# A change to a kernel

A Trainium2 kernel in raw Bass. Each change is traced through the code before it is run; then its result is given, and at the end why.

## The inputs

From the reference program:

~~~python
D_MODEL = 1024
BATCH = 1
SEQ = 1024
DEPTH = 1
D_CONV = D_MODEL
CONV_A_WIDTH = 31
D_RNN = 1536
N_RNN_HEADS = 16
RNN_HEAD_DIM = D_RNN // N_RNN_HEADS
CONV_B_WIDTH = 4
LRU_C = 8.0
D_FF = 4 * D_MODEL
EPS = 1e-6
SPLITS = (D_CONV, D_CONV, D_RNN, D_RNN, D_MODEL, D_MODEL)
D_IN = sum(SPLITS)
CHUNK = 64
GROUP_W = 512
N_GROUPS = 3
D_MIX = N_GROUPS * GROUP_W
H_A = 4
DH_A = GROUP_W // H_A
CONV_K = 4
POOL_WINDOWS = (2, 4, 8, 16)
N_POOL = len(POOL_WINDOWS)
DC_B = GROUP_W // N_POOL
H_C = 4
DH_C = GROUP_W // H_C
N_MEM = 256
_SIZES = (2 * GROUP_W, GROUP_W, GROUP_W, GROUP_W, 2 * H_A, GROUP_W, GROUP_W, GROUP_W, GROUP_W)
N_IN = sum(_SIZES)
_OFFS = tuple(int(v) for v in np.cumsum(_SIZES)[:-1])
_drawn_inputs = setup_inputs
def setup_inputs(seed=0):
    out = dict(first_inputs(seed))
    for name, value in second_inputs(seed + 1).items():
        if name != "x":
            out[name + "_2"] = value
    return out
def setup_inputs(seed=0):
    import zlib
    import numpy as np
    out = dict(_drawn_inputs(seed))
    spreads = {}
    factors = {'g_mix': 4.681,
     'conv_a_b': 3.622,
     'ln_g': 16.255,
     'ln_b': 26.858,
     'b_rg_a': 8.0,
     'b_rg_x': 8.0,
     'g_mlp': 3.041,
     'conv_b_2': 40.015,
     'mem_norm_g_2': 8.0,
     'mlstm_norm_g_2': 4.378,
     'pool_scale_2': 4.824}
    for name, (base, spread) in spreads.items():
        noise = np.random.default_rng([zlib.crc32(name.encode()), seed]).standard_normal(out[name].shape)
        drawn = base * np.exp(spread * noise) if base else spread * noise
        out[name] = __import__('jax').numpy.asarray(drawn.astype(out[name].dtype))
    for name, factor in factors.items():
        out[name] = (out[name] * factor).astype(out[name].dtype)
    return out
~~~

## The kernel

This version passes the check below. Parts that the changes do not touch are left out, as marked.

~~~python
import concourse.bass as bass
from concourse import mybir
from contextlib import ExitStack
F32 = mybir.dt.float32
F32R = mybir.dt.float32r
ALU = mybir.AluOpType
ACT = mybir.ActivationFunctionType
P = 128
HALF = 512
KB = 1024
SEQ = 1024
D = 1024
# ... lines 13 to 22 left out
N_MEM = 256
WINDOWS = (2, 4, 8, 16)
NT = SEQ // P
DT = D // P
BIG = 3.0e38
Z_VA, Z_GA, Z_XB, Z_GB, Z_SA, Z_SB = 0, D, 2 * D, 2 * D + D_RNN, 2 * D + 2 * D_RNN, 3 * D + 2 * D_RNN
Y_QK, Y_V, Y_O, Y_ZA = 0, 2 * GROUP, 3 * GROUP, 4 * GROUP
# ... lines 30 to 39 stand in the diff
NR = D_RNN // P
PAIRS = [(0, 0), (1, 0), (0, 1), (1, 1), (2, 1), (1, 2), (2, 2)]
FC = D_FF // D
NM = N_MEM // P
# ... lines 44 to 46 left out
class Points:
# ... lines 48 to 54 left out
    def up(self, sem, *points, by=1):
        self.count[sem] += by
        for point in points:
            assert not self.rehearsing or point not in self.known, point
            self.known[point] = (sem, self.count[sem])
        return self.sems[sem], by
    def at(self, *point):
        if self.rehearsing and point not in self.known:
            return next(iter(self.sems.values())), 0
        sem, value = self.known[point]
        return self.sems[sem], value
# ... lines 66 to 70 left out
    def wait_ge(self, sem, value):
        if self.past.get(id(sem), 0) < value:
            self.engine.wait_ge(sem, value)
            self.past[id(sem)] = value
# ... lines 75 to 83 left out
        before, self.names[i] = self.names[i], name
        return i, before
def build_program(nc, A, out):
    ctx = ExitStack()
    with ctx:
# ... lines 89 to 96 left out
        def sb(name, where, offset, shape, dt=F32):
            n = 4
            for s in shape[1:]:
                n *= s
            assert region[where] + offset + n <= ends[where], name
            return nc.alloc_sbuf_tensor_at(name, shape, dt, offset=region[where] + offset)
        def pair(name, where, offset, n, width=SEQ):
            return ([sb(f"{name}_hi{i}", where, offset + 8 * width * i, [P, width], F32R) for i in range(n)],
# ... lines 105 to 125 stand in the diff
            row += rows
        C = lambda name, j: par[:, offsets[name] + j:offsets[name] + j + 1]
        CH = lambda name, j: parh[:, offsets[name] + j:offsets[name] + j + 1]
# ... lines 129 to 133 left out
        w_in, w_b_out, w_a_out, w_o = A["w_in"][0], A["w_b_out"][0], A["w_a_out"][0], A["w_o"][0]
        w_1, w_2 = A["w_1"][0], A["w_2"][0]
        w_in2, w_kv, w_out2 = A["w_in_2"][0], A["w_mem_kv_2"][0], A["w_out_2"][0]
# ... lines 137 to 230 left out
        x_t = A["x_t"].rearrange("(j p) t -> p j t", p=P)
# ... lines 232 to 234 left out
        x_total = [sb(f"x_total{half}", "g", 64 * KB + 2048 * half, [P, HALF]) for half in range(2)]
        h = pair("h", "h", 0, DT)
# ... lines 237 to 245 stand in the diff
        def gate_pieces(g, n):
            w = (A["w_rg_a"][0], A["w_rg_x"][0])[n]
            for a, c in PAIRS:
                for q in range(4):
                    r0, r1 = max(q * HEAD, a * P), min((q + 1) * HEAD, (a + 1) * P)
                    c0, c1 = max(q * HEAD, c * P), min((q + 1) * HEAD, (c + 1) * P)
                    if r0 < r1 and c0 < c1:
                        yield (gate_w[n][r0 - a * P:r1 - a * P, PAIRS.index((a, c)), c0 - c * P:c1 - c * P],
# ... lines 254 to 280 left out
        g_final, norm_g = (par[:, offsets[n]:offsets[n] + DT] for n in ("g_final", "norm_g_2"))
# ... lines 282 to 297 left out
        bias = small[:, 80:82]
# ... lines 299 to 317 left out
        D_, K_, M_ = ([sb(f"{name}{n}", "g", o + 4096 * m + 2048 * n, [P, NH, P]) for n in range(2)]
# ... lines 319 to 330 left out
        last_hi, last_lo = (sb(f"last_{n}", "h", 52 * KB + 4096 * m, [P, NH, PAIR], F32R) for m, n in enumerate(("hi", "lo")))
        grow = sb("grow", "h", 60 * KB, [P, D])
        xc_view = xcol[:].rearrange("p (c h) -> p h c", h=NH)
        w_view, a_view = wcol[:].rearrange("p (h c) -> p h c", h=NH), acol[:].rearrange("p (h c) -> p h c", h=NH)
        mp_view = mprev[:].rearrange("p (h c) -> p h c", h=NH)
        part = small[:, 120:120 + 2 * NT].rearrange("p (t c) -> p t c", c=2)
        flat2 = lambda t: t[:].rearrange("p h t -> p (h t)")
        out_rows = out.rearrange("b (t p) d -> p (b t) d", p=P)
        SA_AT_SILU = [(0, 2), (0, 6), (1, 1)]
# ... lines 340 to 346 stand in the diff
        signals = ["pe_done", "act_done", "dve_done", "pool_done", "w_hi_done", "w_lo_done"]
        points = Points({n: ctx.enter_context(nc.semaphore(n)) for n in signals}
                        | {f"{n}_landed": ctx.enter_context(nc.semaphore(f"{n}_landed")) for n in landings})
        up, at, now = points.up, points.at, points.now
        place = {}
        def sync(sp):
            w = Once(sp)
            loaded = [0]
            def landed(name, *point):
                return up(f"{name}_landed", *point, by=16)
            def ahead(k):
                while loaded[0] <= min(k + 1, last_block):
# ... lines 359 to 364 left out
                    for n, ((c0, c1), src) in enumerate(pieces):
                        point = [("raw", i)] if n == len(pieces) - 1 else []
                        sp.dma_start(view[:, :, c0:c1], src).then_inc(*landed(f"raw{i % 2}", *point))
            def load_x(half, j):
                sp.dma_start(x_in[:, j:j + 2, cut(half)], x_t[:, j:j + 2, cut(half)]).then_inc(*landed(f"x{half}_{j}", ("x_in", j, half)))
            def load_gates(g):
                for n in range(2):
                    w.wait_ge(*at("gate_w_clear", n))
                    if g:
                        w.wait_ge(*at("gate", g - 1, 2, n, 1))
                    pieces = list(gate_pieces(g, n))
                    for m, (dst, src) in enumerate(pieces):
                        point = [("gate_w", g, n)] if m == len(pieces) - 1 else []
                        sp.dma_start(dst, src).then_inc(*landed(f"gate{n}", *point))
            sp.dma_start(par[:, 0:DT], A["par"][:, 0:DT]).then_inc(*landed("gain_in", ("g_mix",)))
# ... lines 380 to 392 stand in the diff
                w.wait_ge(*at("uc", j))
                sp.dma_start(uc_dram[j], u_in[j % 2][:, 0:SEQ]).then_inc(*landed(f"spill{j % 2}", ("spilled", j)))
            for g in range(NG):
                load_gates(g)
                if g:
                    spill(2 * g - 2)
                    spill(2 * g - 1)
# ... lines 400 to 405 stand in the diff
            ahead(number["ya", DT - 1] + 3)
            for j in range(DT):
                ahead(number["wo", j] + 2)
                for half in range(2):
# ... lines 410 to 414 left out
                    sp.dma_start(xcols[half][:], x_t[:, j, cut(half)]).then_inc(
# ... lines 416 to 418 left out
            sp.dma_start(mem_in[:], A["mem_2"][0].rearrange("(t p) d -> p t d", p=P)).then_inc(*landed("mem", ("mem_in",)))
            w.wait_ge(*at("cleared"))
            sp.dma_start(gates_raw[:, :, 0:NH], gate_cols(Y_G)).then_inc(*landed("gates"))
            sp.dma_start(gates_raw[:, :, 32:GW], gate_cols(Y_G + NH)).then_inc(*landed("gates", ("gates_in",)))
            sp.dma_start(rcnt[:], A["rcnt"]).then_inc(*landed("rcnt", ("rcnt",)))
            ahead(number["w2", FC - 1, DT - 1] + 2)
            sp.dma_start(bias[0:NH, 0:1], A["b_gates_2"][:, 0:NH].rearrange("l n -> n l")).then_inc(*landed("bias"))
            sp.dma_start(bias[32:32 + NH, 0:1], A["b_gates_2"][:, NH:2 * NH].rearrange("l n -> n l")).then_inc(
# ... lines 427 to 429 left out
            sp.dma_start(rows_dram[0], R(1)).then_inc(*landed("row_out"))
            w.wait_ge(*at("nb_row"))
            sp.dma_start(rows_dram[1], R(4)).then_inc(*landed("row_out"))
            sp.dma_start(mp_dram, mp4).then_inc(*landed("row_out", ("rows_out",)))
# ... lines 434 to 497 left out
        def tensor(pe):
# ... lines 499 to 506 left out
            def three_products(target, left, right, start, point=None, stop=True):
                (lh, ll), (rh, rl) = left, right
                pe.matmul(target, lh, rh, start=start, stop=False, skip_group_check=True)
                pe.matmul(target, lh, rl, start=False, stop=False, skip_group_check=True)
                last = pe.matmul(target, ll, rh, start=False, stop=stop and point is not None, skip_group_check=True)
                if point:
                    last.then_inc(*up("pe_done", *point))
            def block_product(k, name, right, right_name, half, c=0, kt=DT, k0=0, stop=True, used=True):
# ... lines 515 to 518 left out
                for n in range(kt):
                    w.wait_ge(*at(f"{right_name}_lo", k0 + n, half))
                    point = [name] + ([("used", k)] if used else []) if n == kt - 1 else None
                    three_products(b[:], (hi[:, n, cs], lo[:, n, cs]),
# ... lines 523 to 527 left out
            def add_block(key, right, right_name, kt):
                for c in range(2):
                    for half in range(2):
# ... lines 531 to 539 stand in the diff
                b = bank("x_sums", half)
                w.wait_ge(*at("x_total", DT - 1, half))
                for q in range(4):
# ... lines 543 to 549 stand in the diff
                together = [bank(*key, half) for key in keys]
                for n in range(DT):
# ... lines 552 to 554 left out
                    for key, b in zip(keys, together):
# ... lines 556 to 558 left out
                        point = [(*key, half)] + ([("used", k)] if half else []) if n == DT - 1 else None
                        three_products(b[:], (hi[:, n, :], lo[:, n, :]), (h[0][n][:, cut(half)], h[1][n][:, cut(half)]), n == 0, point)
# ... lines 561 to 574 stand in the diff
            x_blocks(FIRST[:2], 0)
            x_blocks(FIRST[2:], 0, x_sums)
# ... lines 577 to 581 left out
            for half in range(2):
                x_blocks([("xb", 0, t) for t in range(1, GT)], half, right_name="h")
            for g in range(NG):
# ... lines 585 to 604 left out
                for c4 in range(4):
                    add_block(("yb", g, c4), vg, f"vg{g}", GT)
            sum_users = ring.names[4:]
# ... lines 608 to 613 stand in the diff
            def var_sum(half):
                w.wait_ge(*at("sq_total", DT - 1, half))
                w.wait_ge(*at("free", *sum_users[2 + half]))
                pe.matmul(sum_banks[half][:], ones_sq[:], sq_total[:, cut(half)], start=True, stop=True).then_inc(
                    *up("pe_done", ("var_sum", half)))
# ... lines 619 to 637 left out
            def x1_sum(half):
                w.wait_ge(*at("square_total", DT - 1, half))
                pe.matmul(sum_banks[half][:], ones_sq[:], squares[half][:], start=True, stop=True, skip_group_check=True).then_inc(
                    *up("pe_done", ("square_sum", half)))
# ... lines 642 to 644 left out
            def stat_sums(half):
                w.wait_ge(*at("square_sums", DT - 1, half))
                for n in range(2):
                    for t in range(half * 4, half * 4 + 4):
                        last = pe.matmul(stat_bank[:, n * NT + t:n * NT + t + 1], square_sum[n][:, t * P:(t + 1) * P], ones[:, 0:1],
                                         start=True, stop=True, skip_group_check=True)
# ... lines 651 to 656 stand in the diff
                    turned = pe.transpose(b[:, q * P:(q + 1) * P], mem_in[:, q % 2, (j + q // 2) * P:(j + q // 2 + 1) * P], ident[:])
                turned.then_inc(*up("pe_done", ("mem_turned", j)))
            def key_block(c):
# ... lines 660 to 662 left out
                for n in range(DT):
                    w.wait_ge(*at("mn_lo", n))
                    three_products(b[:, 0:N_MEM], (hi[:, n, :], lo[:, n, :]), (mn[0][n][:], mn[1][n][:]), n == 0,
# ... lines 666 to 723 left out
            tiles_together([("gates",), ("u", 0)], 0, h3, "h3", lambda: factors(8, 1, "h3_scale", second_scale))
            block_product(number["u", 1], ("u", 1, 0), h3, "h3", 0, used=False)
            tiles_together([("gates",), ("u", 0)], 1, h3, "h3")
# ... lines 727 to 743 left out
            for c in range(NT):
                last = pe.transpose(b[:, c * NH:(c + 1) * NH], row[0][0:NH, c * P:(c + 1) * P], ident[0:NH, 0:NH])
# ... lines 746 to 752 left out
            for g in range(NH):
                for tp in range(NT // 2):
# ... lines 755 to 757 left out
                    for q in range(2):
                        last = pe.matmul(b[:, q * N_MEM:(q + 1) * N_MEM], qc[:, (2 * tp + q) * P:(2 * tp + q + 1) * P], km[:, g, :],
# ... lines 760 to 762 left out
                for tp in range(NT // 2):
                    b = bank("pt", g, tp)
                    w.wait_ge(*at("pr", g, tp))
                    for mt in range(NM):
                        for q in range(2):
                            last = pe.transpose(b[:, (mt * 2 + q) * P:(mt * 2 + q + 1) * P], pr[tp][:, q, mt * P:(mt + 1) * P], ident[:])
# ... lines 769 to 771 left out
                for half in range(2):
# ... lines 773 to 775 left out
                    for mt in range(NM):
                        last = pe.matmul(b[:], vm[:, mt, g * P:(g + 1) * P], pt[:, mt, cut(half)], start=mt == 0, stop=mt == NM - 1)
# ... lines 778 to 782 left out
            def turn_values(g):
                w.wait_ge(*at("v_copy", g, 1))
                for half in range(2):
                    b = bank("v_turn", g, half)
                    for q in range(4):
                        last = pe.transpose(b[:, q * P:(q + 1) * P], work[g % 2][:, (half * 4 + q) * P:(half * 4 + q + 1) * P], ident[:])
# ... lines 789 to 796 left out
            def front(c):
# ... lines 798 to 800 left out
                for g in range(NH):
                    last = pe.matmul(b[:, g * P:(g + 1) * P], k_all[:, g, tok], q_all[:, g, tok], start=True, stop=True)
                last.then_inc(*up("pe_done", ("qk_scores", c)))
                if c < NT - 1:
                    b = bank("k_turn", c)
                    for g in range(NH):
                        last = pe.transpose(b[:, g * P:(g + 1) * P], k_all[:, g, tok], ident[:])
                    last.then_inc(*up("pe_done", ("k_turned", c)))
            def back(c):
# ... lines 810 to 816 left out
                for g in range(NH):
                    gs = slice(g * P, (g + 1) * P)
                    last = pe.matmul(b[:, gs], v_tok[:, c, g, :], D_[n][:, g, :], start=True, stop=c == 0, skip_group_check=True)
                    if c:
                        last = pe.matmul(b[:, gs], state[:, g, :], M_[n][:, g, :], start=False, stop=True, skip_group_check=True)
                last.then_inc(*up("pe_done", ("num", c)))
                b = bank("den", c)
                last = pe.matmul(b[:], ones_sq[:], flat2(D_[n]), start=True, stop=c == 0, skip_group_check=True)
                if c:
                    for g in range(NH):
                        last = pe.matmul(b[:, g * P:(g + 1) * P], nstate[:, g:g + 1].broadcast_to([P, P]), M_[n][:, g, :],
# ... lines 828 to 837 left out
                for g in range(NH):
                    last = pe.matmul(stat_bank[:, g:g + 1], K_[n][:, g, :], ones[:, 0:1], start=True, stop=True)
# ... lines 840 to 845 left out
            def multiply_out(t):
                half, tok, own = t // 4, slice(t * P, (t + 1) * P), slice((t % 2) * P, (t % 2 + 1) * P)
                for m in range(2):
# ... lines 849 to 862 left out
                    for q in range(4):
                        w.wait_ge(*at("y1", 4 * m + q, half))
                        last = pe.matmul(b[:, q * P:(q + 1) * P], y1[4 * m + q][:, tok], ident[:], start=False, stop=q == 3,
# ... lines 866 to 886 left out
        def scalar(act):
# ... lines 888 to 898 left out
            def did(*point):
                return up("act_done", *point)
            def bank(*name):
                return banks[place[name]]
            def split_hi(name, hi, source, scale=1.0):
                act.activation(hi, source, ACT.Copy, scale=scale).then_inc(*did(name))
# ... lines 905 to 939 left out
            def xb_tile(g, t, halves=(0, 1)):
                j = g * GT + t
                for half in halves:
                    w.wait_ge(*(at("scaled", "xb", g, t, half) if ("xb", g, t) in FIRST else at("xb", g, t, half)))
                    w.wait_ge(*(at("xb_conv", j - 1) if j else at("xb_pad")))
                    act.activation(xb_in[:, PAD_B + half * HALF:PAD_B + (half + 1) * HALF], bank("xb", g, t, half)[:], ACT.Identity,
                                   bias=C("b_in", Z_XB // P + j)).then_inc(*did(("xb_in", j, half), ("free", "xb", g, t, half)))
                if 1 in halves:
                    ahead(number["xb", g, t] + 3)
            def gb_tile(g, t, halves=(0, 1)):
                j = g * GT + t
                for half in halves:
# ... lines 952 to 954 left out
                    act.activation(G[t][:, cut(half)], bank("gb", g, t, half)[:], ACT.Identity,
                                   bias=CH("b_in", Z_GB // P + j), scale=0.5).then_inc(*did(("G_in", j, half), ("free", "gb", g, t, half)))
# ... lines 957 to 962 left out
                elif g:
                    w.wait_ge(*at(f"vg{g - 1}_lo", GT - 1, 1))
                act.activation(T1[:], G[t][:], ACT.Square, scale=2.0 * 0.044715 ** 0.5).then_inc(*did(("G_square", j)))
                w.wait_ge(*at("G_cubic", j))
                act.activation(T1[:], T1[:], ACT.Tanh, scale=2.0 * 0.7978845608028654).then_inc(*did(("G_tanh", j)))
            def gate_tile(g, c):
                j = g * GT + c
                for half in range(2):
                    w.wait_ge(*at("gate", g, c, 0, half))
                    if c == 0:
                        w.wait_ge(*at("gelu", g * GT + GT - 1))
                    else:
                        w.wait_ge(*at(f"vg{g}_lo", c - 1, 1))
                    act.activation(T1[:, cut(half)], bank("gate", g, c, 0, half)[:], ACT.Tanh, bias=CH("b_rg_a", j), scale=0.5).then_inc(
                        *did(("r_tanh", j, half)))
                for half in range(2):
                    w.wait_ge(*at("gate", g, c, 1, half))
                    if j:
                        w.wait_ge(*at("scan", j - 1))
                    act.activation(T3[:, cut(half)], bank("gate", g, c, 1, half)[:], ACT.Tanh, bias=CH("b_rg_x", j), scale=0.5).then_inc(
                        *did(("i_tanh", j, half), ("free", "gate", g, c, 1, half)))
                w.wait_ge(*at("r_tanh", j, 1))
                w.wait_ge(*at("decay"))
                act.activation(T2[:], T1[:], ACT.Exp, scale=nsp4[:, j:j + 1], bias=nsp4[:, j:j + 1]).then_inc(*did(("a", j)))
                for half in range(2):
                    act.activation(bank("gate", g, c, 0, half)[:], T1[:, cut(half)], ACT.Exp, scale=nsp8[:, j:j + 1],
                                   bias=nsp8[:, j:j + 1]).then_inc(*did(("a_square", j, half)))
                w.wait_ge(*now("act_done"))
                act.activation(T1[:], T1[:], ACT.Tanh, scale=sp4[:, j:j + 1], bias=sp4[:, j:j + 1]).then_inc(*did(("a_tanh", j)))
                w.wait_ge(*at("free", "gate", g, c, 0, 1))
# ... lines 993 to 1002 stand in the diff
                    w.wait_ge(*at("va", j, half))
                    w.wait_ge(*(at("u_pad") if j < 2 else at("spilled", j - 2)))
                    act.activation(u_in[n][:, PAD_A + half * HALF:PAD_A + (half + 1) * HALF], bank("va", j, half)[:], ACT.Identity,
                                   bias=CH("b_in", Z_VA // P + j), scale=0.5).then_inc(*did(("va_half", j, half), ("free", "va", j, half)))
                ahead(number["va", j] + 3)
            def conv_gates(j):
                for half in range(2):
                    b = bank("ga", j, half)
                    w.wait_ge(*at("ga", j, half))
                    act.activation(b[:], b[:], ACT.Tanh, bias=CH("b_in", Z_GA // P + j), scale=0.5).then_inc(*did(("ga_tanh", j, half)))
                ahead(number["ga", j] + 3)
            def sb_tile(j, halves=(0, 1)):
                for half in halves:
                    b = bank("sb", j, half)
                    w.wait_ge(*at("sb", j, half))
                    act.activation(b[:], b[:], ACT.Tanh, bias=CH("b_in", Z_SB // P + j), scale=0.5).then_inc(*did(("sb_tanh", j, half)))
                if 1 in halves:
                    ahead(number["sb", j] + 3)
            def sa_tile(j):
                for half in range(2):
                    w.wait_ge(*at("sa", j, half))
                    w.wait_ge(*(at("mixed", j - STAGED, half) if j >= STAGED else at("uc", DT - 1)))
                    w.wait_ge(*at("yb", NG - 1, 3, 1, 1))
# ... lines 1026 to 1028 left out
            w.wait_ge(*at("par"))
# ... lines 1030 to 1045 left out
            for t in range(1, GT):
                xb_tile(0, t)
            w.wait_ge(*at("lam_min"))
            act.activation(small[:, 32:32 + NR], small[:, 16:16 + NR], ACT.Exp).then_inc(*did(("lam_exp",)))
# ... lines 1050 to 1061 stand in the diff
                    xb_tile(g + 1, 2)
                    gb_tile(g + 1, 0)
                else:
                    gate_tile(g, 0)
# ... lines 1066 to 1071 stand in the diff
                        sb_tile(j)
                for c4 in range(4):
                    ahead(number["yb", g, c4] + 3)
# ... lines 1075 to 1077 left out
            w.wait_ge(*at("yb", NG - 1, 3, 1, 1))
            for n, (j, half) in enumerate(by_half):
# ... lines 1080 to 1091 left out
            for half in range(2):
                for j in range(DT + 1):
                    if j < DT:
# ... lines 1095 to 1099 left out
                        act.activation(mean_banks[j % 2][:], uc[j][:, cut(half)], ACT.Tanh, bias=CH("ln_b", j), scale=0.5).then_inc(
# ... lines 1101 to 1343 left out
            def front(c):
# ... lines 1345 to 1356 left out
                if c:
                    w.wait_ge(*at("mprev"))
                    for g in range(NH):
                        act.activation(M_[n][:, g, :], M_[n][:, g, :], ACT.Exp, scale=-1.0,
                                       bias=mprev[:, g * NT + c:g * NT + c + 1]).then_inc(*did(("qa_exp", c, g)))
# ... lines 1362 to 1468 left out
        def vector(dve):
            w = Once(dve)
            split = [0]
            def ahead(k):
                while split[0] <= min(k, last_block):
# ... lines 1474 to 1479 left out
                    dve.tensor_tensor(lo, raw_, hi.bitcast(F32), ALU.subtract).then_inc(*up("w_lo_done", ("w", i)))
            def did(*point):
                return up("dve_done", *point)
# ... lines 1483 to 1486 left out
            def split_lo(name, lo, value, hi, *more):
                dve.tensor_tensor(lo, value, hi.bitcast(F32), ALU.subtract).then_inc(*did(name, *more))
            def scaled_lo(name, lo, value, scale, hi, *more):
                dve.scalar_tensor_tensor(lo, value, scale, hi.bitcast(F32), ALU.mult, ALU.subtract).then_inc(*did(name, *more))
            def mean(columns, name):
                v_ = stat[:, columns]
                dve.tensor_scalar(v_, v_, 1.0 / D, EPS, ALU.mult, ALU.add).then_inc(*did((f"{name}_mean",)))
            def inverse(columns, name):
# ... lines 1495 to 1501 stand in the diff
                dve.memset(u_in[n][:, 0:PAD_A], 0.0).then_inc(*did(*([("u_pad",)] if n else [])))
            def x_tiles(half, *tiles):
                for j in tiles:
                    w.wait_ge(*at("xg_hi", j, half))
                    scaled_lo(("xg_lo", j, half), h[1][j][:, cut(half)], x_in[:, j, cut(half)], C("g_mix", j), h[0][j][:, cut(half)])
# ... lines 1507 to 1513 left out
            def x_factors(half):
                columns = slice(half * 4, half * 4 + 4)
                w.wait_ge(*at("x_sum", half))
                dve.tensor_scalar(stat[:, columns], bank("x_sums", half)[:, 0:4], 1.0 / D, EPS, ALU.mult, ALU.add).then_inc(
                    *did((f"x{half}_mean",), ("free", "x_sums", half)))
                inverse(columns, f"x{half}")
            def x_scale(half):
                w.wait_ge(*at("x_scale", half))
                dve.tensor_copy(x_total[half][:], bank("x_scale", half)[:]).then_inc(*did(("free", "x_scale", half)))
# ... lines 1523 to 1534 left out
                    dve.scalar_tensor_tensor(x_z[j % 4][:], x_in[:, j, cut(half)], C("g_mix", j), x_total[half][:], ALU.mult,
                                             ALU.mult).then_inc(*did(("x_z", j, half)))
# ... lines 1537 to 1544 left out
            x_tiles(0, 4, 5)
            x_totals(0, 1, 2, 3)
# ... lines 1547 to 1553 stand in the diff
            x_totals(1, *range(1, DT))
            x_scale(0)
# ... lines 1556 to 1569 left out
            def xb_tile(g, t):
# ... lines 1571 to 1573 left out
                if g:
                    w.wait_ge(*at("gate", g - 1, 1 if t == 0 else 2, 1, 1))
                for m in range(TAPS_B):
                    weight, source = C("conv_b_w", m * NR + j), xb_in[:, m:m + SEQ]
                    own()
                    if m == 0:
                        dve.tensor_scalar(v[t][:], source, weight, C("conv_b_b", j), ALU.mult, ALU.add).then_inc(*did())
# ... lines 1581 to 1583 left out
            def gb_tile(g, t):
# ... lines 1585 to 1587 left out
                dve.scalar_tensor_tensor(T1[:], T1[:], 1.0, G[t][:], ALU.add, ALU.mult).then_inc(*did(("G_cubic", j)))
                taps(1)
                w.wait_ge(*at("G_tanh", j))
                dve.scalar_tensor_tensor(G[t][:], T1[:], 1.0, G[t][:], ALU.add, ALU.mult).then_inc(*did(("gelu", j)))
            def gate_tile(g, c):
                j = g * GT + c
                for half in range(2):
                    w.wait_ge(*at("a_square", j, half))
                    w.wait_ge(*at("a_tanh", j))
                    dve.scalar_tensor_tensor(T1[:, cut(half)], bank("gate", g, c, 0, half)[:], 1.0, T1[:, cut(half)], ALU.add,
                                             ALU.mult).then_inc(*did(("free", "gate", g, c, 0, half)))
# ... lines 1599 to 1602 left out
                dve.memset(T1[:, 0:1], 0.5).then_inc(*did())
                own()
                dve.tensor_tensor(T3[:], T1[:], T3[:], ALU.mult).then_inc(*did())
                own()
                dve.tensor_tensor_scan(T1[:], T2[:], T3[:], 0.0, ALU.mult, ALU.add).then_inc(*did(("scan", j)))
                own()
                dve.tensor_tensor(T1[:], T1[:], G[c][:], ALU.mult).then_inc(*did(("lru", j), ("gated", g, c)))
# ... lines 1610 to 1617 stand in the diff
            def taps(n):
                n *= 1.75
                while n > 0 and tap[0] < started[0]:
                    j, s = tap
                    u, out_, i, kind = u_in[j % 2], u_in[j % 2][:, 0:SEQ], (s - 1) // 3, (s - 1) % 3
                    weight = lambda m: C("conv_a_w", m * DT + j)
# ... lines 1624 to 1627 left out
                    elif s > LAST:
                        if s == LAST + 1:
                            dve.scalar_tensor_tensor(out_[:, 0::2], evens[:, 0:HALF], C("conv_a_b", j), odds[:], ALU.add, ALU.add).then_inc(
# ... lines 1631 to 1651 left out
                            dve.tensor_scalar(both_[:], source, total, C("conv_a_b", j), ALU.mult, ALU.add).then_inc(*did())
# ... lines 1653 to 1692 left out
                    dve.scalar_tensor_tensor(yb[j][:, cut(half)], bank("sb", j, half)[:], 1.0, yb[j][:, cut(half)], ALU.add,
                                             ALU.mult).then_inc(*did(("m", j, half), ("free", "sb", j, half)))
# ... lines 1695 to 1700 left out
            lam = par[:, offsets["lam"]:offsets["lam"] + NR]
# ... lines 1702 to 1704 left out
            dve.tensor_tensor(lb, la, lam, ALU.min).then_inc(*did(("lam_min",)))
# ... lines 1706 to 1725 left out
            dve.tensor_scalar(sp4[:, 0:NR], la, LRU_C / 2, None, ALU.mult).then_inc(*did())
            dve.tensor_scalar(nsp4[:, 0:NR], la, -LRU_C / 2, None, ALU.mult).then_inc(*did())
            dve.tensor_scalar(nsp8, la, -LRU_C, None, ALU.mult).then_inc(*did(("decay",)))
            own()
            tap_pairs = par[:, offsets["conv_a_w"]:offsets["conv_a_w"] + 2 * NO * DT].rearrange("p (i k j) -> p i k j", k=2, j=DT)
            dve.tensor_tensor(tap_sums, tap_pairs[:, :, 0, :], tap_pairs[:, :, 1, :], ALU.add).then_inc(*did())
            for g in range(NG):
# ... lines 1733 to 1738 stand in the diff
                    taps(2)
                    gate_tile(g, 0)
                    taps(2)
# ... lines 1742 to 1747 stand in the diff
                    conv_input(2 * g + 1)
                    taps(2)
# ... lines 1750 to 1755 left out
                else:
                    gate_tile(g, 0)
                    taps(2)
# ... lines 1759 to 1764 stand in the diff
                    taps(6)
                    for j in range(EARLY):
# ... lines 1767 to 1772 stand in the diff
                taps(7)
            while tap[0] < DT:
                taps(1)
            w.wait_ge(*at("yb", NG - 1, 3, 1, 1))
# ... lines 1777 to 1816 left out
                    dve.scalar_tensor_tensor(uc[j][:, cut(half)], uc[j][:, cut(half)], C("ln_g", j), sum_banks[half][:], ALU.mult,
                                             ALU.mult).then_inc(*did(("z", j, half)))
# ... lines 1819 to 2087 left out
                    dve.scalar_tensor_tensor(t[:], b[:], CH("pool_scale_2", g), zb[:, cut(half)], ALU.mult, ALU.mult).then_inc(
                        *did(("yp_product", g, half), ("free", "pw", g, half)))
# ... lines 2090 to 2113 left out
                    dve.scalar_tensor_tensor(y1[j][:, cut(half)], x1[j][:, cut(half)], C("g_final", j), b[:], ALU.mult,
                                             ALU.mult).then_inc(*did(("y1_start", j, half), *([("free", "y1_scale", half)] if j == DT - 1 else [])))
# ... lines 2116 to 2161 left out
                        dve.tensor_scalar(to, source, weight, CH("conv_b_2", j), ALU.mult, ALU.add).then_inc(*did())
# ... lines 2163 to 2280 left out
                    dve.scalar_tensor_tensor(ov[:, g, :], ov[:, g, :], CH("mlstm_norm_g_2", g), qv[:, g, :], ALU.mult,
                                             ALU.mult).then_inc(*did())
# ... lines 2283 to 2304 left out
            for c in range(NT):
# ... lines 2306 to 2332 left out
                if c == 3:
                    w.wait_ge(*at("last_hi"))
                    split_lo(("last_lo",), last_lo[:], last_raw[:], last_hi[:])
# ... lines 2336 to 2342 left out
            for t in (6, 7):
                norm_start(t)
                norm_end(t)
        def gpsimd(pool):
            w = Once(pool)
            for n in range(2):
                pool.memset(gate_w[n][:], 0.0).then_inc(*up("pool_done", ("gate_w_clear", n)))
            w.wait_ge(*at("w1", FC - 1, DT - 1, 1))
            pool.memset(gates_raw[:], 0.0).then_inc(*up("pool_done", ("cleared",)))
        for program in (tensor, scalar, vector, gpsimd, sync):
            program(Rehearsal())
        points.begin()
# ... lines 2355 to 2360 left out
def kernel(**inputs):
# ... lines 2362 to 2365 left out
    arrays, A = {}, {}
    tokens = np.arange(P)
    rcnt = np.ones((P, 16 * NH), np.float32)
# ... lines 2369 to 2377 left out
    for name, a in [*inputs.items(), *constants.items()]:
        a = np.ascontiguousarray(a)
        arrays[f"in_{name}"] = a
        A[name] = nc.dram_tensor(f"in_{name}", a.shape, mybir.dt.from_np(a.dtype), kind="ExternalInput").ap()
# ... lines 2382 to 2385 left out
~~~

## The check

Each version is built for the chip and then run in the instruction-level simulator with its race detector on. The run must end, and the outputs must be finite and agree with the reference within bounds. A version can fail by a data race, a semaphore race, a deadlock, NaN or inf, wrong values, a read of memory that it has not written, or a refusal by the build. The simulator fills memory that was never written with NaN and refuses most reads of bytes that still belong to an earlier tile. The race detector takes semaphore waits and drains, with what follows from them, as order. Queue order serves between TensorE's matmuls and transposes, except in the row-tile case below; on another engine it does not order a compute instruction's write after an earlier compute instruction's read, whatever the distance. It also counts as data races, when nothing orders them, two engines on one PSUM bank and 32-partition quadrant, reads included; two matmuls from different row tiles of one tiling mode into one bank and quadrant; and two Pool instructions in which different Q7 cores both read or both write the same 16 partitions, the cores being counted from each operand's start partition. A wait on an engine's compute instruction covers its earlier compute instructions. Most reads of SBUF or PSUM bytes last written under another tensor's name are refused, padding included.

## Change 1, to the kernel above

~~~diff
--- before.py
+++ after.py
@@ -30,10 +30,10 @@
 Y_G = 5 * GROUP
 Y_U = Y_G + 2 * NH
 Y_ZB, Y_QC, Y_ZC = Y_U + GROUP, Y_U + 2 * GROUP, Y_U + 3 * GROUP
-PARAMS = [("g_mix", 8), ("b_in", 56), ("conv_a_b", 8), ("ln_g", 8), ("ln_b", 8), ("conv_b_b", 12),
-          ("b_rg_a", 12), ("b_rg_x", 12), ("lam", 12), ("conv_b_w", 48), ("conv_a_w", 248), ("g_mlp", 8),
-          ("g_final", 8), ("norm_g_2", 8), ("conv_w_2", 32), ("conv_b_2", 8), ("mlstm_norm_g_2", 4),
-          ("pool_scale_2", 4), ("mem_norm_g_2", 8)]
+PARAMS = [("g_mix", 8), ("b_in", 56), ("ln_b", 8), ("b_rg_a", 12), ("b_rg_x", 12), ("conv_w_2", 32), ("conv_b_2", 8),
+          ("mlstm_norm_g_2", 4), ("pool_scale_2", 4), ("conv_a_b", 8), ("ln_g", 8), ("conv_b_b", 12), ("lam", 12),
+          ("conv_b_w", 48), ("conv_a_w", 248), ("g_mlp", 8), ("g_final", 8), ("norm_g_2", 8), ("mem_norm_g_2", 8)]
+HALVED = 144
 ROWS = sum(n for _, n in PARAMS)
 assert ROWS == 4 * P
 NG, GT = D_RNN // (3 * P), 3
@@ -105,21 +105,22 @@
                     [sb(f"{name}_lo{i}", where, offset + 8 * width * i + 4 * width, [P, width], F32R) for i in range(n)])
         cut = lambda half: slice(half * HALF, (half + 1) * HALF)
         par = sb("par", "const", 0, [P, ROWS])
-        parh = sb("parh", "const", 2048, [P, ROWS])
-        ident = sb("ident", "const", 4096, [P, P])
-        ones = sb("ones", "const", 4608, [P, 8])
-        sp4 = sb("sp4", "const", 4640, [P, 16])
-        nsp4 = sb("nsp4", "const", 4704, [P, 16])
-        stat = sb("stat", "const", 4768, [P, 32])
-        small = sb("small", "const", 4896, [P, 192])
-        xcol = sb("xcol", "const", 5664, [P, 32])
-        mprev = sb("mprev", "const", 5792, [P, 32])
-        wcol = sb("wcol", "const", 5920, [P, 32])
-        acol = sb("acol", "const", 6048, [P, 32])
-        gcol = sb("gcol", "const", 6176, [P, 16])
-        rcnt = sb("rcnt", "const", 6240, [P, 64])
-        mask = sb("mask", "const", 6528, [P, P])
-        ones_sq = sb("ones_sq", "const", 7040, [P, P])
+        parh = sb("parh", "const", 2048, [P, HALVED])
+        ones = sb("ones", "const", 2624, [P, 8])
+        sp4 = sb("sp4", "const", 2656, [P, 16])
+        nsp4 = sb("nsp4", "const", 2720, [P, 16])
+        stat = sb("stat", "const", 2784, [P, 32])
+        small = sb("small", "const", 2912, [P, 192])
+        gate_hi = sb("gate_hi", "const", 3680, [P, 7, P], F32R)
+        ident = sb("ident", "const", 3680, [P, P])
+        ones_sq = sb("ones_sq", "const", 4192, [P, P])
+        xcol = sb("xcol", "const", 4704, [P, 32])
+        mprev = sb("mprev", "const", 4832, [P, 32])
+        wcol = sb("wcol", "const", 4960, [P, 32])
+        acol = sb("acol", "const", 5088, [P, 32])
+        gcol = sb("gcol", "const", 5216, [P, 16])
+        rcnt = sb("rcnt", "const", 5280, [P, 64])
+        mask = sb("mask", "const", 5536, [P, P])
         offsets, row = {}, 0
         for name, rows in PARAMS:
             offsets[name] = row
@@ -237,9 +238,11 @@
         yb = [sb(f"yb{j}", "y", 4096 * j, [P, SEQ]) for j in range(DT)]
         o = 0
         xb_in = sb("xb_in", "g", o, [P, SEQ + 32]); o += 4 * (SEQ + 32)
+        ident_x, ones_x = (sb(name, "g", o + 4096 * (t + 1), [P, P]) for t, name in enumerate(("ident_x", "ones_x")))
         v = [sb(f"v{t}", "g", o + 4096 * t, [P, SEQ]) for t in range(GT)]; o += 4096 * GT
         T1, T2, T3 = (sb(f"lru{i}", "g", o + 4096 * i, [P, SEQ]) for i in range(3)); o += 3 * 4096
-        gate_w = [sb(f"gate_w{n}", "g", o + 3584 * n, [P, len(PAIRS), P]) for n in range(2)]; o += 2 * 3584
+        gate_w = [sb(f"gate_w{n}", "g", o + 3584 * n, [P, len(PAIRS), P]) for n in range(2)]
+        gate_lo = sb("gate_lo", "g", o, [P, len(PAIRS), P], F32R); o += 2 * 3584
         G = [sb(f"gelu{t}", "g", o + 4096 * t, [P, SEQ]) for t in range(GT)]; o += 4096 * GT
         vg = pair("vg", "g", o, GT); o += 8192 * GT
         nsp8 = small[:, 144:144 + NR]
@@ -340,7 +343,7 @@
         by_half = [(j, half) for half in range(2) for j in range(DT)]
         add_keys = {"yb": GT, "ob": NH, "oc": NH}
         landings = (["par", "gain_in"] + [f"x{half}_{j}" for half in range(2) for j in range(0, DT, 2)] + ["raw0", "raw1"]
-                    + ["ident", "mask", "gate0", "gate1", "xc0", "xc1", "mem", "gates", "bias", "rcnt", "row_out", "mp", "last", "gain"]
+                    + ["ident", "ident_x", "mask", "gate0", "gate1", "xc0", "xc1", "mem", "gates", "bias", "rcnt", "row_out", "mp", "last", "gain"]
                     + [f"{n}{i}" for n in ("mb", "nb") for i in range(2)] + [f"sz_in{p}" for p in range(NP)]
                     + ["sz_out0", "sz_out1"] + [f"out{n}" for n in range(NT)] + [ "spill0", "spill1"]
                     + [f"uc{j}" for j in range(KEPT)])
@@ -380,13 +383,12 @@
             for j in range(0, DT, 2):
                 load_x(0, j)
                 ahead(0)
-            sp.dma_start(ident[:], A["ident"]).then_inc(*landed("ident", ("ident",)))
+            sp.dma_start(ident_x[:], A["ident"]).then_inc(*landed("ident_x", ("ident_x",)))
             sp.dma_start(par[:, DT:], A["par"][:, DT:]).then_inc(*landed("par", ("par_in",)))
             load_x(1, 0)
             ahead(1)
             for j in range(2, DT, 2):
                 load_x(1, j)
-            sp.dma_start(mask[:], A["mask"]).then_inc(*landed("mask", ("mask",)))
             ahead(number["xb", 0, 2] + 3)
             def spill(j):
                 ahead(number["va", j + 2] + 1)
@@ -400,6 +402,8 @@
                 ahead(number["yb", g, 3] + 1)
             w.wait_ge(*at(f"vg{NG - 1}_lo", GT - 1, 1))
             w.wait_ge(*at("gate", NG - 1, GT - 1, 1, 1))
+            sp.dma_start(ident[:], A["ident"]).then_inc(*landed("ident", ("ident",)))
+            sp.dma_start(mask[:], A["mask"]).then_inc(*landed("mask", ("mask",)))
             for j in range(KEPT):
                 w.wait_ge(*at("spilled", j))
                 sp.dma_start(uc[j][:], uc_dram[j]).then_inc(*landed(f"uc{j}", ("reloaded", j)))
@@ -531,9 +535,11 @@
                         block_product(number[key], (*key, c, half), right, right_name, half, c=c, kt=kt, used=(c, half) == (1, 1))
             def spread(column, half, name, b=None):
                 b = b or bank(name, half)
+                unit = ident_x if name == "x_scale" else ident
+                w.wait_ge(*at("ident_x" if name == "x_scale" else "ident"))
                 for q in range(4):
                     t = half * 4 + q
-                    last = pe.matmul(b[:, q * P:(q + 1) * P], stat[:, column + t:column + t + 1].broadcast_to([P, P]), ident[:],
+                    last = pe.matmul(b[:, q * P:(q + 1) * P], stat[:, column + t:column + t + 1].broadcast_to([P, P]), unit[:],
                                      start=True, stop=True)
                 last.then_inc(*up("pe_done", (name, half)))
             def x_sums(half):
@@ -543,7 +549,6 @@
                     last = pe.matmul(b[:, q:q + 1], x_total[half][:, q * P:(q + 1) * P], ones[:, 0:1], start=True, stop=True)
                 last.then_inc(*up("pe_done", ("x_sum", half)))
             def x_spread(half):
-                w.wait_ge(*at("ident"))
                 w.wait_ge(*at(f"x{half}"))
                 spread(0, half, "x_scale")
             def x_blocks(keys, half, between=None, right_name="xg"):
@@ -561,14 +566,21 @@
             def gate_tile(g, c):
                 rows_ = [a for a, cc in PAIRS if cc == c]
                 for n in range(2):
-                    w.wait_ge(*at("gate_w", g, n))
+                    w.wait_ge(*(at("gate_w", g, n) if n else at("gate_lo", g)))
                     for half in range(2):
                         b = bank("gate", g, c, n, half)
                         for m, a in enumerate(rows_):
+                            if n == 0:
+                                w.wait_ge(*at("v_lo", g, a))
+                                i = PAIRS.index((a, c))
+                                three_products(b[:], (gate_hi[:, i, :], gate_lo[:, i, :]), (vg[0][a][:, cut(half)], vg[1][a][:, cut(half)]),
+                                               m == 0, [("gate", g, c, 0, half)] if m == len(rows_) - 1 else None)
+                                continue
                             w.wait_ge(*at("rnn_in", g, a))
                             last = pe.matmul(b[:], gate_w[n][:, PAIRS.index((a, c)), :], v[a][:, cut(half)], start=m == 0,
                                              stop=m == len(rows_) - 1)
-                        last.then_inc(*up("pe_done", ("gate", g, c, n, half)))
+                        if n:
+                            last.then_inc(*up("pe_done", ("gate", g, c, n, half)))
             def conv_blocks(j):
                 block(("va", j), h, "h")
                 block(("ga", j), h, "h")
@@ -608,6 +620,7 @@
             ring.names, ring.turn = ring.names[:4], 0
             def mean_sum(half):
                 w.wait_ge(*at("uc_total", DT - 1, half))
+                w.wait_ge(*at("ones_sq"))
                 w.wait_ge(*at("free", *sum_users[half]))
                 pe.matmul(mean_banks[half][:], ones_sq[:], uc_total[:, cut(half)], start=True, stop=True).then_inc(
                     *up("pe_done", ("mean_sum", half)))
@@ -651,6 +664,7 @@
                 last.then_inc(*up("pe_done", ("stat", half)))
             def turn_memory(j):
                 b = bank("mem", j)
+                w.wait_ge(*at("ident"))
                 w.wait_ge(*at("mem_normed", 0))
                 w.wait_ge(*at("mem_normed", 1))
                 for q in range(4):
@@ -993,10 +1007,22 @@
                 act.activation(T1[:], T1[:], ACT.Sqrt, scale=0.25).then_inc(*did(("keep", j)))
                 if c == 2:
                     conv_values(2 * g + 1)
-                w.wait_ge(*at("lru", j))
+                if c != 1:
+                    gated(g, c)
+            def gated(g, c):
+                w.wait_ge(*at("lru", g * GT + c))
+                w.wait_ge(*at("gate", g, min(c + 1, GT - 1), 0, 1))
+                split_hi((f"vg{g}_hi", c), vg[0][c][:], T1[:])
+            def gate_inputs(g):
+                for t in range(GT):
+                    w.wait_ge(*at("rnn_in", g, t))
+                    if g:
+                        w.wait_ge(*at("yb", g - 1, 3, 1, 1))
+                    split_hi(("v_hi", g, t), vg[0][t][:], v[t][:])
+                w.wait_ge(*at("gate_w", g, 0))
                 if g:
-                    w.wait_ge(*at("yb", g - 1, 3, 1, 1))
-                split_hi((f"vg{g}_hi", c), vg[0][c][:], T1[:])
+                    w.wait_ge(*at("gate", g - 1, GT - 1, 0, 1))
+                split_hi(("gate_hi", g), gate_hi[:], gate_w[0][:])
             def conv_values(j):
                 n = j % 2
                 for half in range(2):
@@ -1050,12 +1076,14 @@
             for g in range(NG):
                 for t in range(1 if g else 2, GT):
                     gb_tile(g, t)
+                gate_inputs(g)
                 if g + 1 < NG:
                     conv_values(2 * g)
                     conv_gates(2 * g)
                     gate_tile(g, 0)
                     gate_tile(g, 1)
                     xb_tile(g + 1, 0)
+                    gated(g, 1)
                     gate_tile(g, 2)
                     conv_gates(2 * g + 1)
                     xb_tile(g + 1, 1)
@@ -1066,6 +1094,7 @@
                     gate_tile(g, 1)
                     conv_values(2 * g)
                     conv_gates(2 * g)
+                    gated(g, 1)
                     gate_tile(g, 2)
                     conv_gates(2 * g + 1)
                     for j in range(EARLY):
@@ -1495,7 +1524,7 @@
                 w.wait_ge(*at(f"{name}_root"))
                 dve.reciprocal(stat[:, columns], stat[:, columns]).then_inc(*did((name,)))
             dve.memset(ones[:], 1.0).then_inc(*did())
-            dve.memset(ones_sq[:], 1.0).then_inc(*did(("ones",)))
+            dve.memset(ones_x[:], 1.0).then_inc(*did(("ones",)))
             dve.memset(xb_in[:, 0:PAD_B], 0.0).then_inc(*did(("xb_pad",)))
             for n in range(2):
                 dve.memset(u_in[n][:, PAD_A + SEQ:], 0.0).then_inc(*did())
@@ -1547,7 +1576,7 @@
             x_tiles(0, 6, 7)
             ahead(2)
             w.wait_ge(*at("par_in"))
-            dve.tensor_scalar(parh[:], par[:], 0.5, None, ALU.mult).then_inc(*did(("par",)))
+            dve.tensor_scalar(parh[:], par[:, 0:HALVED], 0.5, None, ALU.mult).then_inc(*did(("par",)))
             x_totals(0, 4, 5, 6, 7)
             x_tiles(1, *range(DT))
             x_factors(0)
@@ -1610,8 +1639,17 @@
                 if c == 2:
                     ahead(number["va", 2 * g + 1] + 3)
                 taps(2)
+                if c != 1:
+                    gated(g, c)
+            def gated(g, c):
                 w.wait_ge(*at(f"vg{g}_hi", c))
                 split_lo((f"vg{g}_lo", c, 0), vg[1][c][:], T1[:], vg[0][c][:], (f"vg{g}_lo", c, 1))
+            def gate_inputs(g):
+                for t in range(GT):
+                    w.wait_ge(*at("v_hi", g, t))
+                    split_lo(("v_lo", g, t), vg[1][t][:], v[t][:], vg[0][t][:])
+                w.wait_ge(*at("gate_hi", g))
+                split_lo(("gate_lo", g), gate_lo[:], gate_w[0][:], gate_hi[:])
             tap = [0, 0]
             started = [0]
             LAST = 3 * NE
@@ -1733,6 +1771,7 @@
                 for t in range(1 if g else 2, GT):
                     gb_tile(g, t)
                     taps(4)
+                gate_inputs(g)
                 if g + 1 < NG:
                     taps(8)
                     conv_input(2 * g)
@@ -1742,6 +1781,7 @@
                     gate_tile(g, 1)
                     taps(2)
                     xb_tile(g + 1, 0)
+                    gated(g, 1)
                     taps(2)
                     gate_tile(g, 2)
                     taps(4)
@@ -1759,6 +1799,7 @@
                     gate_tile(g, 1)
                     conv_input(2 * g)
                     taps(3)
+                    gated(g, 1)
                     gate_tile(g, 2)
                     taps(5)
                     conv_input(2 * g + 1)
@@ -1767,6 +1808,8 @@
                         ahead(number["sb", j] + 3)
                         taps(1 if j else 5)
                 yb_blocks(g)
+            w.wait_ge(*at("gate", NG - 1, GT - 1, 0, 1))
+            dve.memset(ones_sq[:], 1.0).then_inc(*did(("ones_sq",)))
             for j in range(EARLY, DT - 2):
                 mix_gate(j)
                 ahead(number["sb", j] + 3)
~~~

### Trace

1. The hunks in order.
- `PARAMS` is reordered and `HALVED = 144` is added.
- The "const" layout changes. `parh` shrinks to [P, 144], and `gate_hi` (F32R, 3584 bytes at 3680) lies over `ident`, `ones_sq`, `xcol` to `mask`.
- `ident_x` and `ones_x` lie over `v1` and `v2`. `gate_lo` (F32R) lies over `gate_w[0]`.
- The landing semaphore `ident_x` is added.
- Sync loads `ident_x` early; the `ident` and `mask` loads move behind the gate phase.
- `spread` picks `unit` and waits for it; `x_spread` loses its `ident` wait.
- Tensor `gate_tile` for n = 0 uses `three_products` on `gate_hi`, `gate_lo`, `vg`.
- `mean_sum` waits for "ones_sq" and `turn_memory` for "ident".
- Scalar and vector get `gated` and `gate_inputs`; `gated(g, 1)` moves behind `xb_tile(g + 1, 0)`.
- The early memset goes to `ones_x`, and `ones_sq` is set after the g loop.

2. `parh`. The first nine entries sum to 8+56+8+12+12+32+8+4+4 = 144, and the whole list to 512. The printed `CH` names are `b_in`, `ln_b`, `b_rg_a`, `b_rg_x`, `conv_b_2`, `mlstm_norm_g_2` and `pool_scale_2`, all among those nine. `g_mix` stays first, as `par[:, 0:DT]` needs. The host packing of "par" is left out.

3. Const space. `parh` ends at 2624, `small` at 2912+768 = 3680, and `gate_hi` at 7264, below the old end of 7040+512 = 7552. `mask` ends at 6048. The space closes.

4. `gate_lo` against the zero fill. The Pool program runs `pool.memset(gate_w[n][:], 0.0)` once, before everything, and this code is unchanged. `load_gates(g)` writes only the pieces from `gate_pieces`. With 3·128 = 4·HEAD, HEAD is 96. Does a load cover the whole tile? For pair (1, 0), rows are 128..255 and columns 0..127:
- q = 0 has r0 = 128, r1 = 96, so it is empty.
- q = 1 has rows 128..191 and columns 96..127, which gives `gate_w[n][0:64, 1, 96:128]`.
- q = 2 has c0 = 192, c1 = 128, so it is empty.

Everything else in that slot keeps the memset's bytes. For pair (0, 0), q = 0 covers [0:96, 0:96] and q = 1 covers [96:128, 96:128]; the two off-diagonal blocks are never loaded.

5. Names on those bytes, trip by trip. `gate_lo = sb("gate_lo", "g", o, ...)` uses the same `o` as `gate_w0`, and both are 3584 bytes.
- g = 0: Pool writes all of `gate_w0` and the DMAs write the pieces. Scalar `split_hi(("gate_hi", 0), gate_hi[:], gate_w[0][:])` reads bytes written as `gate_w0`. Vector `split_lo(("gate_lo", 0), gate_lo[:], gate_w[0][:], gate_hi[:])` reads them the same way and then writes all 3584 bytes under the name `gate_lo`. The matmuls read `gate_lo`, which matches.
- g = 1: `load_gates(1)` waits on `("gate", 0, 2, 0, 1)`, which orders it after TensorE's reads of `gate_lo`, and rewrites only the pieces as `gate_w0`. The unloaded parts, such as `gate_w[0][64:128, 1, :]`, were last written as `gate_lo`. Scalar `gate_inputs(1)` then reads `gate_w[0][:]` whole.

The values there are 0 − 0 = 0 and would be numerically right. The check, however, refuses this read of bytes last written under another tensor's name, padding included. No printed line clears `gate_w[0]` again: "gate_w_clear" is raised once per n. The read at g = 1 is refused on every schedule, provided the run gets that far (NG = 1536/384 = 4).

6. Does group 0 deadlock first? Scalar order: `gate_inputs(0)` waits on "rnn_in" (0, t), which vector `xb_tile` produces before the loop, and on "gate_w" (0, 0). Sync's `load_gates(0)` needs only the Pool clear after `ahead(number["xb", 0, 2] + 3)`. Vector `gate_inputs(0)` waits on "v_hi" and "gate_hi", both raised without needing later vector work.
- `gated(0, 0)` waits on `("gate", 0, 1, 0, 1)`. That matmul group needs a ring bank and "v_lo", and TensorE's order in lines 585 to 604 is left out.
- Scalar `gate_tile(0, 1)` waits on `vg0_lo` (0, 1), which vector `gated(0, 0)` raises earlier.
- Scalar `xb_tile(1, 0)` sits before `gated(0, 1)` and waits on "xb" (1, 0) from TensorE, while `gated(0, 1)` waits on `("gate", 0, 2, 0, 1)`.
- Vector `xb_tile(1, 0)` waits on `("gate", 0, 1, 1, 1)`, which comes earlier.
- Scalar `gate_tile(0, 2)` waits on `vg0_lo` (1, 1), now after `gated(0, 1)`.

No cycle appears among the printed lines. The bank ring is unseen, so a stall there stays possible.

7. Reuse of `vg`. Tile c is read by gate columns: a = 0 by c = 0, 1; a = 1 by c = 0, 1, 2; a = 2 by c = 1, 2. `gated` waits for column min(c+1, 2), which gives 1, 2, 2, the last reader in each case. Vector's write of `vg[1][c]` follows `vg{g}_hi`, which follows that wait. In `gate_inputs`, the overwrite waits on `("yb", g - 1, 3, 1, 1)`. Scalar's read of `v[t]` precedes "v_hi", "v_lo" and the gate points on which vector `xb_tile` waits before rewriting `v[t]`. These close.

8. `ident_x` and `ones_x`. `ident_x` sits on `v1` and is read by `spread(0, half, "x_scale")` after its landing. Vector rewrites `v[1]` in `xb_tile(0, 1)`. That block depends on `h`, which comes from `x_z` and so from `x_scale`; the exact lines are left out. Whether any left-out line reads `ones_x`, or `ones_sq` before its late memset, is not seen. The printed `x_sums` uses `ones` only. The first `gate_hi` write covers bytes not written before, since the `ident` and `mask` loads and the `ones_sq` memset moved.

9. Late loads. The `ident` and `mask` DMAs follow `("gate", 3, 2, 1, 1)`, which covers TensorE's reads of `gate_hi`. They also follow `vg3_lo`, which covers vector's earlier read in `split_lo`. The `ones_sq` memset waits on `("gate", 3, 2, 0, 1)`, and that point follows "gate_lo", vector's own read. `mean_sum` waits on "ones_sq", and `var_sum` and `x1_sum` come later on TensorE. All of this lies after group 1 in any case.

10. Operands and points. `gate_hi` is written by ScalarE and `gate_lo` by VectorE as F32R in SBUF, through the existing `split_hi` and `split_lo`. The DMAs still target the F32 `gate_w`, so no cast arises. The point `("gate", g, c, 0, half)` is raised once, by `three_products`, because the old increment is now under `if n:`. `split_lo` works in place with an identical pattern and two tensor inputs, both starting at partition 0.

11. Weighing. The certain fault is step 5: `split_hi(("gate_hi", 1), gate_hi[:], gate_w[0][:])` reads padding last written as `gate_lo` in group 0. A ring stall (step 6) or an early race on `v1` (step 8) would come sooner, but neither is shown by a printed line. The forecast is a refused read of memory holding another tensor's data.

Verdict before the run: it reads memory that it has not written, or goes out of bounds (chance of passing: 6 in 100).

### Result

The version read memory that it had not written, or went out of bounds.

~~~text
RuntimeError: Attempt to read data for sbuf tensor gate_w0_122 (id: 79) accessed memory that's potentially conflicting with
  - gate_lo_124 (line 102, 
~~~

## Trying a fix

Step 5 of the trace found this fault. The message's `gate_w0_122` is `gate_w[0]`, and `gate_lo_124` is the tensor laid over it; the text is cut inside "(line 102,", which names the allocation line in `sb`. A repair must give the unloaded blocks zeros under `gate_w0` before each later load.

~~~diff
--- before.py
+++ after.py
@@ -376,4 +376,6 @@
                     if g:
                         w.wait_ge(*at("gate", g - 1, 2, n, 1))
+                        if n == 0:
+                            w.wait_ge(*at("gate_w_again", g))
                     pieces = list(gate_pieces(g, n))
                     for m, (dst, src) in enumerate(pieces):
@@ -2391,4 +2393,7 @@
             for n in range(2):
                 pool.memset(gate_w[n][:], 0.0).then_inc(*up("pool_done", ("gate_w_clear", n)))
+            for g in range(1, NG):
+                w.wait_ge(*at("gate", g - 1, GT - 1, 0, 1))
+                pool.memset(gate_w[0][:], 0.0).then_inc(*up("pool_done", ("gate_w_again", g)))
             w.wait_ge(*at("w1", FC - 1, DT - 1, 1))
             pool.memset(gates_raw[:], 0.0).then_inc(*up("pool_done", ("cleared",)))
~~~

Each new memset follows the last product that reads `gate_lo`, and with it both splits' reads of `gate_w[0]`. The loads follow the memset, so the whole tile again belongs to `gate_w0`. Pool waits only on TensorE's earlier group, so no cycle arises, and `pool_done` gains three ordered increments before "cleared". The run had not gone past group 1: the last group's bank order and the late constants over `gate_hi` may still hide a fault in left-out lines. Chance of passing: 77 in 100.

The patched version passed the check.

The run confirms that clearing `gate_w[0]` before each later load ends the refusal, and that no second fault shows; the patched version was not run on a chip. The patch quiets the check: the padding already held zero. It puts a Pool memset between TensorE's last read and the reload. "A repair must give the unloaded blocks zeros" is too strong: splitting the whole tile in group 0 and only the loaded blocks from group 1 on would also avoid the read. In that variant group 0 still splits the whole tile, because the products read whole slots of `gate_hi` and `gate_lo`, padding included, and so need that padding written under those names.

## Why change 1 failed

The rule comes from the check: most reads of bytes last written under another tensor's name are refused, padding included. In the original kernel no other tensor wrote those bytes between groups, so one clear sufficed.

Only the checker objects. By the code the padding holds 0 − 0 = 0 and the reads are ordered by semaphores, so the repair restores the name and changes no value (not run on a chip).

The trace in hindsight. Steps 4 and 5 decided it, and both hold.

Step 4 inferred HEAD = 96 from 3·128 = 4·HEAD, its definition being left out; the reference's 1536 // 16 = 96 agrees. Steps 6 and 8 rested on left-out lines: TensorE's order, the bank ring, whether anything reads `ones_x`, and the chain ordering `v1` behind `ident_x`. The patched version mends none of them and passes, so in the simulator neither the ring stall nor the race on `v1` occurs.

To carry over. When a new tensor is laid over a tile that is cleared once and only partly reloaded in each loop trip, check who last wrote the unloaded padding, and under which name, before the second trip reads the tile whole.
